# A change to a kernel

A Trainium2 kernel in raw Bass. Each change is traced through the code before it is run; then its result is given, and at the end why.

## The inputs

From the reference program:

~~~python
D_MODEL = 1024
BATCH = 1
SEQ = 256
DEPTH = 2
N_HEADS_A = 8
HEAD_DIM_A = 64
KV_LATENT = 256
IDX_HEADS = 8
IDX_DIM = 64
TOPK_MAX = 256
Q_BLOCK = 128
SSM_D_INNER = 1024
SSM_HEADS = 16
SSM_HEAD_DIM = SSM_D_INNER // SSM_HEADS
SSM_GROUPS = 2
SSM_STATE = 128
SSM_CONV = 4
SSM_CHUNK = 128
SC_WIDTH = D_MODEL
SC_CONV = 3
D_FF = -(-8 * D_MODEL // (3 * 256)) * 256
EPS = 1e-6
A_SIZES = (N_HEADS_A * HEAD_DIM_A, KV_LATENT, IDX_HEADS * IDX_DIM, IDX_DIM, IDX_HEADS)
B_SIZES = (SSM_D_INNER, SSM_D_INNER + 2 * SSM_GROUPS * SSM_STATE, SSM_HEADS)
D_IN_EVEN = sum(A_SIZES) + sum(B_SIZES)
D_OUT_EVEN = N_HEADS_A * HEAD_DIM_A + SSM_D_INNER
DEPTH_2 = 1
NORM_EPS = 1e-6
HG_HEADS = 4
HG_KDIM = 128
HG_VDIM = 128
HG_CHUNK = 64
HG_WIDTH = HG_HEADS * HG_KDIM
ATT_GROUPS = ((128, 1), (512, 4), (2048, 16))
ATT_N_GROUPS = 3
ATT_HEADS_PER_GROUP = 4
ATT_HEAD_DIM = 64
ATT_BLOCK = 128
ATT_WIDTH = ATT_N_GROUPS * ATT_HEADS_PER_GROUP * ATT_HEAD_DIM
PEER_HEADS = 8
def setup_inputs(seed=0):
    out = dict(first_inputs(seed))
    for name, value in second_inputs(seed + 1).items():
        if name != "x":
            out[name + "_2"] = value
    return out
def setup_inputs(seed=0):
    import zlib
    import numpy as np
    out = dict(_drawn_inputs(seed))
    spreads = {}
    factors = {'l0_kv_norm': 4.246,
     'l1_ffn_norm': 2.712,
     'norm1_g_2': 2.761,
     'hg_norm_g_2': 13.186,
     'hg_lb_logits_2': 43.493,
     'q_norm_g_2': 6.319,
     'k_norm_g_2': 25.147,
     'norm2_g_2': 24.288}
    for name, (base, spread) in spreads.items():
        noise = np.random.default_rng([zlib.crc32(name.encode()), seed]).standard_normal(out[name].shape)
        drawn = base * np.exp(spread * noise) if base else spread * noise
        out[name] = __import__('jax').numpy.asarray(drawn.astype(out[name].dtype))
    for name, factor in factors.items():
        out[name] = (out[name] * factor).astype(out[name].dtype)
    return out
~~~

## The kernel

This version passes the check below. Parts that the changes do not touch are left out, as marked.

~~~python
from contextlib import ExitStack
import concourse.bass as bass
import numpy as np
from concourse import mybir
ALU = mybir.AluOpType
ACT = mybir.ActivationFunctionType
AX = mybir.AxisListType
F32 = mybir.dt.float32
F32R = mybir.dt.float32r
U32 = mybir.dt.uint32
P = 128
S = 256
NT = S // P
D = 1024
# ... lines 15 to 18 left out
UNIT = 1024
SLOTS = 4
# ... lines 21 to 23 left out
H_A, DH_A, KV = 8, 64, 256
# ... lines 25 to 32 left out
PEER_H, PEER_K, NKEYS = 8, 16, 128
GATED = 56
EARLY = NKEYS - GATED
BUILD_ITERS = 2
BUILD_UNITS = GATED // BUILD_ITERS
PICKED = 32
T = S - PICKED
LANES = P // PICKED
FETCH = 3
# ... lines 42 to 73 left out
        self.name, self.iters, self.units, self.first = name, iters, units, first
# ... lines 75 to 79 left out
def stream_phases():
# ... lines 81 to 92 left out
    out += [("peer_early0", EARLY // 4 - 1, 4), ("peer_early1", 1, 4), ("peer_build", BUILD_ITERS, BUILD_UNITS),
            ("peer_late", EARLY // 4, 4), ("peer_rest", GATED // 4, 4)]
    phases, first = {}, 0
    for name, iters, units in out:
        phases[name] = Phase(name, iters, units, first)
        first += iters * units
    return phases, first
# ... lines 100 to 103 left out
def bank_turns():
# ... lines 105 to 157 left out
    norm(6)
    out += [("rb6", 2, 1)]
    out += [("pq0", 0, 2), ("pq1", 1, 2)]
    out += [(f"ps{j}", j % 4, 1) for j in range(8)]
    out += [(f"early{q}", 4 + q, EARLY // 4) for q in range(4)]
# ... lines 163 to 170 stand in the diff
def count_turns():
    used, full, at = [0] * 8, [0] * 8, {}
    for name, bank, iters in bank_turns():
        at[name] = (bank, used[bank], full[bank])
        used[bank] += iters
# ... lines 176 to 179 left out
def build(nc, stream, x, vec, row, row2, kv_w, br_w, key_w, u_rows, v_rows, gain_row, spill, out):
# ... lines 181 to 185 left out
    with ctx:
        ring = sb("ring", [P, SLOTS, UNIT])
        X = sb("X", [P, NT, D])
# ... lines 189 to 219 left out
        RB = XN[:, 1, 2 * P:2 * P + S]
# ... lines 221 to 224 left out
        banks01 = ctx.enter_context(nc.psum_tensor("banks0_and_1", [P, 1024], F32))
        psum = [banks01[:, 0:512], banks01[:, 512:1024]]
        psum += [ctx.enter_context(nc.psum_tensor(f"bank{b}", [P, 512], F32)) for b in range(2, 8)]
        class Plan:
            def __init__(self, at=0):
                self.at = at
            def take(self, size, split=None, **k):
                v = arena[:, self.at:self.at + size]
                self.at += size
                assert self.at <= ARENA, self.at
                return v.rearrange(split, **k) if split else v
# ... lines 236 to 244 left out
        SC = a.take(NT * S, "p (n f) -> p n f", n=NT)
# ... lines 246 to 271 left out
        ST = b.take(3 * 512, "p (n f) -> p n f", n=3)
# ... lines 273 to 296 left out
        TS = c.take(NT * 128, "p (n h c) -> p n h c", n=NT, h=PEER_H)
        PU = c.take(NT * 128, "p (n f) -> p n f", n=NT)
        PF = c.take(2 * 128, "p (k f) -> p k f", k=2)
        SEL = c.take(NT * 3 * P, "p (n w c) -> p n w c", n=NT, w=3)
# ... lines 301 to 304 left out
        fetched = arena[:, NKEYS * T + D:NKEYS * T + (1 + FETCH) * D].rearrange("p (b f) -> p b f", b=FETCH)
# ... lines 306 to 325 left out
        loaded = [sem(f"unit_in_slot{s}") for s in range(SLOTS)]
        split = [sem(f"unit_of_slot{s}_split") for s in range(SLOTS)]
# ... lines 328 to 332 left out
        vector_chain = sem("vector_chain")
# ... lines 334 to 337 left out
        def ev(name):
            if name not in events:
                events[name] = sem(name)
            return events[name]
# ... lines 342 to 345 left out
        def slot(phase, e):
            return (PHASES[phase].first + e) % SLOTS
        def turn_of(phase, e, i=0, more=0):
            p = PHASES[phase]
            return (p.first + e) // SLOTS + more if isinstance(i, int) and i == 0 else \
                i * (p.units // SLOTS) + ((p.first + e) // SLOTS + more)
# ... lines 352 to 359 left out
        def half_slot(phase, e, k):
            return (2 * (PHASES[phase].first + e) + k) % HSLOTS
# ... lines 362 to 382 left out
        class Chain:
            def __init__(self, eng, semaphore):
                self.eng, self.sem, self.n, self.i, self.start = eng, semaphore, 0, 0, 0
            def __call__(self, ins):
                ins.then_inc(self.sem, 1)
# ... lines 388 to 391 left out
            def leave(self, iters):
                assert self.n - self.start == self.per, (self.n - self.start, self.per)
                self.n += self.per * (iters - 1)
                self.i = 0
        def over_chunks(eng, name, chunks, m, up, body, chain=None, per=0, second=None):
# ... lines 397 to 417 left out
        per_head = lambda v, n: v.unsqueeze(2).broadcast_to([P, n, SSM_P])
# ... lines 419 to 423 left out
            return v.rearrange("p (n f) -> p n f", f=head_group(i)[2])
        DIL_WIDTHS = [GROUPS * P * (i % NT + 1) for i in range(NT * 4)]
        block = ctx.enter_context(nc.Block())
        @block.sync
        def _(sp):
# ... lines 429 to 440 stand in the diff
                for g in range(LANES):
                    lanes = slice(g * PICKED, (g + 1) * PICKED)
                    sp.dma_start(pick_index[lanes, :], index_u[last_tokens, lanes]).then_inc(ev("pick_index_in"), 16)
                    sp.dma_start(pick_gate[lanes, :], SEL[last_tokens, 1, 2, lanes]).then_inc(ev("pick_gate_in"), 16)
            def spill_one(n):
                sp.wait_ge(*read_out(f"build{n % 3}", n // 3))
                sp.dma_start(spill[n], stage[:, n % STAGED, :]) \
                    .then_inc(ev(f"spilled{n % STAGED}"), 16)
            def back_one(n):
                sp.dma_start(back[:, n % BACK, :], spill[n]).then_inc(ev(f"back{n % BACK}_in"), 16)
            for p in PHASES.values():
                if p.iters == 1:
                    for e in range(p.units):
                        if p.first + e >= SLOTS:
                            sp.wait_ge(split[slot(p.name, e)], turn_of(p.name, e))
                        sp.dma_start(ring[:, slot(p.name, e), :], stream[p.first + e]) \
# ... lines 457 to 462 stand in the diff
                        sp.wait_ge(split[slot(p.name, e)], turn_of(p.name, e, i))
                        sp.dma_start(ring[:, slot(p.name, e), :], stream[p.first + n]) \
                            .then_inc(loaded[slot(p.name, e)], 16)
                        if n >= SPILL_LAG:
                            spill_one(n - SPILL_LAG)
                    for n in range(GATED - SPILL_LAG, GATED):
                        spill_late.append(n)
                elif p.name == "peer_rest":
                    for n in range(GATED):
                        i, e = n // 4, n % 4
                        sp.wait_ge(split[slot(p.name, e)], turn_of(p.name, e, i))
                        sp.dma_start(ring[:, slot(p.name, e), :], stream[p.first + n]) \
                            .then_inc(loaded[slot(p.name, e)], 16)
                        if n > SLOTS and n - SLOTS + BACK - 1 < GATED:
                            sp.wait_ge(ev("reweighed"), n - SLOTS)
                            back_one(n - SLOTS + BACK - 1)
                elif p.name == "peer_late":
                    for n in range(EARLY):
                        i, e = n // 4, n % 4
                        sp.wait_ge(split[slot(p.name, e)], turn_of(p.name, e, i))
                        sp.dma_start(ring[:, slot(p.name, e), :], stream[p.first + n]) \
                            .then_inc(loaded[slot(p.name, e)], 16)
                        if spill_late:
                            spill_one(spill_late.pop(0))
                        if n == EARLY - BACK - 2:
                            for b in range(STAGED):
                                sp.wait_ge(ev(f"spilled{b}"), 16 * loop_turns(GATED, STAGED, b))
                            sp.wait_ge(*full("G3", GROUPS_OF_4 // 4 - 1))
                        if EARLY - BACK - 2 <= n < EARLY - 2:
                            back_one(n - (EARLY - BACK - 2))
                else:
                    with sp.Fori(0, p.iters) as i:
                        for e in range(p.units):
                            sp.wait_ge(split[slot(p.name, e)], turn_of(p.name, e, i))
# ... lines 497 to 504 stand in the diff
                t, h = k // 2, k % 2
                sp.wait_ge(ev("rows_added"), n + 1)
                sp.dma_start(out[t * P:(t + 1) * P, h * HALF:(h + 1) * HALF],
                             X[:, t, h * HALF:(h + 1) * HALF]).then_inc(stored, 16)
            sp.wait_ge(stored, 16 * 4)
        @block.gpsimd
        def _(pool):
# ... lines 512 to 515 left out
            pool.dma_start(rows[:], row.partition_broadcast(P)).then_inc(ev("rows_loaded"), 16)
# ... lines 517 to 531 left out
            def split_unit(phase, e, i=0):
                for k in range(2):
                    hs = half_slot(phase, e, k)
                    pool.wait_ge(*half_rounded(phase, e, i, k))
                    nc.gpsimd.tensor_tensor(w_lo[:, hs, :], ring[:, slot(phase, e), k * HALF:(k + 1) * HALF],
                                            w_hi[:, hs, :].bitcast(F32), ALU.subtract) \
                        .then_inc(split[slot(phase, e)] if k else first_split, 1)
            def fetch(s):
                if s == 0:
                    pool.wait_ge(ev("copies_made"), 1)
                    pool.wait_ge(ev("pick_index_in"), 16 * LANES)
                if s >= FETCH:
                    pool.wait_ge(ev("pick_used"), s - FETCH + 1)
                k = s % PICKED
                nc.gpsimd.indirect_dma_start(fetched[:, s % FETCH, :], None, (u_rows if s < PICKED else v_rows),
                                             bass.IndirectOffsetOnAxis(pick_index[:, k:k + 1], 0)) \
                    .then_inc(ev(f"fetched{s % FETCH}"), 16)
            def make_selector():
                pool.wait_ge(ev("copies_made"), 1)
                chain(nc.gpsimd.memset(selector[:], 0.0))
                into = selector[:, P - PICKED:P]
                for g in range(LANES):
                    chain(nc.gpsimd.tensor_tensor(into, into, ident[:, g * PICKED:(g + 1) * PICKED], ALU.add))
                pool.sem_inc(ev("selector_made"), 1)
            for p in PHASES.values():
                if p.name in ("peer_late", "peer_rest"):
                    continue
                if p.name == "peer_build":
# ... lines 560 to 569 stand in the diff
                            begun += 1
                    make_selector()
                    for s in range(begun, 2 * PICKED):
                        fetch(s)
                elif p.iters == 1:
                    for e in range(p.units):
                        split_unit(p.name, e)
# ... lines 577 to 579 left out
                else:
                    with pool.Fori(0, p.iters) as i:
                        for e in range(p.units):
                            split_unit(p.name, e, i)
                if p.name == "l0_feature":
                    pool.dma_start(final_gain, row2.partition_broadcast(P)).then_inc(ev("final_gain_loaded"), 16)
# ... lines 586 to 589 left out
        def _(pe):
# ... lines 591 to 596 left out
            def norm(n):
# ... lines 598 to 600 left out
                for j in range(4):
# ... lines 602 to 604 left out
                    transposes(f"hT{n}_{j}", [X[:, t, cc * P:(cc + 1) * P] for cc in (2 * j, 2 * j + 1)
# ... lines 606 to 617 left out
            def feature(dst, phase, e, i=0, after=None, between=None):
                for half in range(2):
                    pe.wait_ge(*half_split(phase, e, i, half))
                    for c in range(4):
# ... lines 622 to 624 left out
                        elif after is not None and k % 2 == 0:
                            pe.wait_ge(*read_out(f"hT{after}_{k // 2}"))
                        last = passes(dst, weights(phase, e, half, slice(c * P, (c + 1) * P)),
# ... lines 628 to 1119 left out
            def experts():
# ... lines 1121 to 1131 left out
                for j in range(8):
                    t, h0, half = j // 4, 4 * (j % 4 // 2), slice(64 * (j % 2), 64 * (j % 2) + 64)
# ... lines 1134 to 1140 left out
                    pe.wait_ge(*read_out(f"hT6_{j}"))
                for phase, at in (("peer_early0", 0), ("peer_early1", PHASES["peer_early0"].iters)):
                    with pe.Fori(0, PHASES[phase].iters) as i:
                        for q in range(4):
                            pe.wait_ge(*before_turn(f"early{q}", i + at))
                            feature_apart(bank(f"early{q}"), phase, q, i, n=T)
                    if at == 0:
                        for t in range(NT):
                            pe.wait_ge(ev("chosen"), t + 1)
                            pe.wait_ge(*before_turn(f"sel{t}"))
                            transposes(f"sel{t}", [SEL[:, t, w, :] for w in range(3)])
                def scatter(g, i):
                    j = i * BUILD_GROUPS + g
                    name = f"G{j % 4}"
                    pe.wait_ge(*before_turn(name, j // 4))
                    pe.wait_ge(ev("one_hot"), j + 1)
                    for n in range(4):
# ... lines 1158 to 1160 left out
                for i in range(BUILD_ITERS):
                    for g in range(BUILD_GROUPS):
# ... lines 1163 to 1165 left out
                        feature_apart(bank(f"build{c % 3}"), "peer_build", g, i, n=T)
                def late_unit(n):
                    phase, at = ("peer_late", n) if n < EARLY else ("peer_rest", n - EARLY)
                    pe.wait_ge(ev("late_act"), n + 1)
                    for half in range(2):
                        pe.wait_ge(*half_split(phase, at % 4, at // 4, half))
                        for c in range(4):
                            k = 4 * half + c
                            high, low = weights(phase, at % 4, half, slice(c * P, (c + 1) * P))
                            dst = bank(f"acc6_{k}")
                            if n == 0:
                                pe.wait_ge(*before_turn(f"acc6_{k}"))
# ... lines 1178 to 1188 left out
                pe.wait_ge(ev("pick_used"), 2 * PICKED)
                for half in range(2):
                    cols = slice(half * HALF, (half + 1) * HALF)
                    first, second = f"picked_rows{half}", f"picked_rows{2 + half}"
                    pe.wait_ge(ev("by_feature"), 2 * half + 2)
                    mm(bank(second)[:], selector[:], expert_sum[:, cols], start=True, stop=False, skip_group_check=True)
                    for c in range(4):
                        k, at = 4 * half + c, slice(c * P, (c + 1) * P)
                        pe.wait_ge(ev("by_feature"), k + 1)
                        last = nc.tensor.transpose(bank(first)[:, at], by_feature[:, k, 0:P], ident[:])
# ... lines 1199 to 1216 left out
        def _(act):
# ... lines 1218 to 1226 left out
            def follow(phase, e, i=0, halves=range(2)):
                at = PHASES[phase].first + e + AHEAD + (i * PHASES[phase].units if isinstance(i, int) else 0)
                if at < NUNITS:
                    round_unit(phase, e + AHEAD, i, halves)
# ... lines 1231 to 1233 left out
            def scale_on_diagonal(n):
                act.wait_ge(ev("inverse_rms"), NTH[n] + 1)
                for t in range(NT):
                    ins = A(diag[:, t * P:(t + 1) * P], ident[:], ACT.Copy, scale=stat[:, 6 + t:7 + t])
                ins.then_inc(ev("diag"), 1)
# ... lines 1239 to 1244 left out
            def norm_final():
                high(5, "final_norm")
                for t in range(NT):
                    A(XN[:, t, :], X[:, t, :], ACT.Square, accum_out=gstat[:, t:t + 1]).then_inc(ev("final_ssq"), 1)
                follow("l2_token", 0)
                for t in range(NT):
                    act.wait_ge(ev("x_final"), t + 1)
                    act.wait_ge(ev("final_ssq"), t + 1)
                    A(XN[:, t, :], X[:, t, :], ACT.Square, accum_out=gstat[:, 2 + t:3 + t]).then_inc(ev("final_ssq"), 1)
# ... lines 1254 to 1267 left out
            def square(t):
                A(XN[:, t, :], X[:, t, :], ACT.Square, accum_out=stat[:, t:t + 1]).then_inc(ev("ssq"), 1)
# ... lines 1270 to 1282 left out
            def mixer0():
# ... lines 1284 to 1338 left out
                def attend(i):
# ... lines 1340 to 1342 left out
                    if i < HEAD_GROUPS:
                        t, heads, w = head_group(i)
                        act.wait_ge(ev("dsa_max"), i + 1)
                        for n, h in enumerate(heads):
                            v = LG0[:, i % 2, n * w:(n + 1) * w]
                            k = 4 * (i % 2) + n
                            ins = A(v, v, ACT.Exp, bias=att[:, k:k + 1], accum_out=sums[:, t * H_A + h:t * H_A + h + 1])
                        ins.then_inc(ev("dsa_weights"), 1)
# ... lines 1351 to 1417 left out
                def turned(j):
                    act.wait_ge(*full(f"yT{j}"))
                    for c in range(2):
                        ins = A(h_hi[:, (4 + 2 * j + c) % 8, :], bank(f"yT{j}")[:, c * S:(c + 1) * S], ACT.Copy,
                                scale=vcol("ssm_norm", 2 * j + c))
                    ins.then_inc(ev("yT_high"), 1)
# ... lines 1424 to 1584 left out
            def experts():
# ... lines 1586 to 1596 left out
                for j in range(8):
                    if j < 4:
                        act.wait_ge(ev("h_scaled"), j + 1)
# ... lines 1600 to 1608 left out
                before_last = 4 * PHASES["peer_early0"].iters
                for u in range(EARLY):
                    phase, at = ("peer_early0", u) if u < before_last else ("peer_early1", u - before_last)
# ... lines 1612 to 1621 left out
                    for t, after in enumerate((32, 58)):
                        if u == after:
                            act.wait_ge(ev("top_diff"), t + 1)
                            A(TS[:, t, :, :], TS[:, t, :, :], ACT.Exp,
                              scale=stat[:, 6 + t:7 + t]).then_inc(ev("top_exp"), 1)
# ... lines 1627 to 1632 left out
                activated(EARLY - 1)
# ... lines 1634 to 1637 left out
                act.wait_ge(ev("pick_index_in"), 16 * LANES)
                act.wait_ge(ev("pick_gate_in"), 16 * LANES)
                for n in range(GROUPS_OF_4):
                    i, g = n // BUILD_GROUPS, n % BUILD_GROUPS
                    act.wait_ge(*full(f"G{n % 4}", n // 4))
# ... lines 1643 to 1653 stand in the diff
                    A(stage[:, n % STAGED, :], bank(f"build{n % 3}")[:, T:2 * T], ACT.Copy).then_inc(ev("build_low"), 1)
                    if n:
                        staged(n - 1)
                staged(GATED - 1)
                def late_half(n, half):
                    if n < NKEYS:
                        phase, at = ("peer_late", n) if n < EARLY else ("peer_rest", n - EARLY)
                        round_unit(phase, at % 4, at // 4, (half,))
                def late_step(n):
                    phase, at = ("peer_late", n) if n < EARLY else ("peer_rest", n - EARLY)
                    nxt = n + 1
                    act.wait_ge(*(unit_used(phase, at % 4 - 1, at // 4) if at else
                                  unit_used("peer_build", BUILD_UNITS - 1, BUILD_ITERS - 1) if n == 0 else
                                  unit_used("peer_late", 3, EARLY // 4 - 1)))
                    if nxt >= EARLY:
                        act.wait_ge(ev("reweighed"), nxt - EARLY + 1)
                    A(A_hi[:, nxt % 2, 0:T], chunk(GATED + nxt if nxt < EARLY else nxt - EARLY),
# ... lines 1671 to 1674 left out
                for n in range(NKEYS - 1):
                    late_step(n)
                    if n == PICK_UNITS[PICKED - 21] + 1:
                        act.wait_ge(ev("pick_used"), PICKED)
                        A(pick_act, pick_act, ACT.Gelu).then_inc(ev("pick_gelu"), 1)
                for k in range(KC):
                    act.wait_ge(ev("features_summed"), k + 1)
                    A(by_feature[:, k, :], bank(f"acc6_{k}")[:, 0:T], ACT.Copy).then_inc(ev("features_copied"), 1)
# ... lines 1683 to 1707 left out
        def _(dve):
            V = nc.vector
            chain = Chain(dve, vector_chain)
            def low_part(n, gain, nth):
                for j in range(4):
                    dve.wait_ge(ev("h_high"), 4 * (nth - 1) + j + 1)
                    for c in range(2):
                        ins = V.scalar_tensor_tensor(h_lo[:, 2 * j + c, :], bank(f"hT{n}_{j}")[:, c * S:(c + 1) * S],
                                                     vcol(gain, 2 * j + c), h_hi[:, 2 * j + c, :].bitcast(F32),
                                                     ALU.mult, ALU.subtract)
                    ins.then_inc(*((ev("query_low"), 1) if n == 6 else frees(f"hT{n}_{j}")))
            def norm_final(nth):
                low_part(5, "final_norm", nth)
                dve.wait_ge(ev("final_gain_loaded"), 16)
                for t in range(NT):
                    dve.wait_ge(ev("final_ssq"), NT)
                    V.tensor_tensor(X[:, t, :], X[:, t, :], final_gain, ALU.mult).then_inc(ev("x_final"), 1)
# ... lines 1725 to 1739 left out
                for t in range(NT):
                    ins = V.tensor_scalar(diag[:, t * P:(t + 1) * P], ident[:], stat[:, 6 + t:7 + t], None, ALU.mult)
                ins.then_inc(ev("diag"), 1)
            def norm_late(n, gain, nth):
# ... lines 1744 to 1747 left out
                V.reciprocal(stat[:, 6:8], stat[:, 4:6]).then_inc(ev("inverse_rms"), 1)
# ... lines 1749 to 1755 left out
            def rescaled(n, gain):
                dve.wait_ge(ev("query_low"), 4)
                for j in range(4):
                    for c in range(2):
                        v = bank(f"hT{n}_{j}")[:, c * S:(c + 1) * S]
                        ins = V.scalar_tensor_tensor(v, v, vcol(gain, 2 * j + c), RB, ALU.mult, ALU.mult)
                    ins.then_inc(ev("h_scaled"), 1)
# ... lines 1763 to 1767 left out
            def add_to_residual(n, phase, e, i=0):
                for h in range(2):
                    dve.wait_ge(halves_used, number(phase, e, i, 2, h + 1))
                    for t in range(NT):
                        cols = slice(h * 512, (h + 1) * 512)
                        k = 2 * t + h
                        if n in SCALED_SUMS:
                            V.scalar_tensor_tensor(X[:, t, cols], bank(f"acc{n}_{k}")[:], stat[:, 6 + t:7 + t],
                                                   X[:, t, cols], ALU.mult, ALU.add).then_inc(*frees(f"acc{n}_{k}"))
# ... lines 1777 to 1779 left out
            def attention_step(name, i, lg, widths, parts, output):
                n = len(widths)
                if i < n:
                    if i >= 2:
                        dve.wait_ge(*full(f"{name}_pT{i - 2}_{(widths[i - 2] + 511) // 512 - 1}"))
                    for bk, segments in enumerate(parts(i)):
                        dve.wait_ge(*full(f"{name}_s{i}_{bk}"))
                        for at, to, w, scale, mask in segments:
                            ins = V.scalar_tensor_tensor(lg[:, i % 2, to:to + w], bank(f"{name}_s{i}_{bk}")[:, at:at + w],
                                                         scale, mask, ALU.mult, ALU.add)
                        ins.then_inc(*frees(f"{name}_s{i}_{bk}"))
# ... lines 1791 to 1801 left out
            def mixer0():
# ... lines 1803 to 1827 left out
                def scores(t):
                    w = (t + 1) * P
                    for j, (t1, heads, name) in enumerate(INDEX_BANKS):
# ... lines 1831 to 1833 left out
                        for n, h in enumerate(heads):
                            v = bank(name)[:, n * w:(n + 1) * w]
                            if h == 0:
                                ins = V.tensor_scalar(SC[:, t, 0:w], v, small[:, t, h:h + 1], None, ALU.mult)
                            else:
                                ins = V.scalar_tensor_tensor(SC[:, t, 0:w], v, small[:, t, h:h + 1], SC[:, t, 0:w],
# ... lines 1840 to 1842 left out
                        ins.then_inc(*frees(name))
# ... lines 1844 to 1912 left out
                def segments(i):
                    t, q = i // 4, i % 4
                    dve.wait_ge(*full(f"ab{i}"))
                    for h in range(4):
                        col, v = 96 + t * 16 + q * 4 + h, bank(f"ab{i}")[:, h * P:(h + 1) * P]
                        ins = V.tensor_scalar(v, v, dts[:, col:col + 1], 0.0, ALU.subtract, ALU.min)
                    ins.then_inc(ev("segments"), 1)
# ... lines 1920 to 1963 left out
                def low_gated(j):
                    dve.wait_ge(ev("yT_high"), j + 1)
                    for c in range(2):
                        to = (4 + 2 * j + c) % 8
                        ins = V.scalar_tensor_tensor(h_lo[:, to, :], bank(f"yT{j}")[:, c * S:(c + 1) * S],
                                                     vcol("ssm_norm", 2 * j + c), h_hi[:, to, :].bitcast(F32),
                                                     ALU.mult, ALU.subtract)
                    ins.then_inc(*frees(f"yT{j}"))
                CONVS = {1: (0,), 2: (1,), 4: (2,), 5: (3, 4)}
                for u in range(12):
# ... lines 1974 to 1997 left out
                    if u == 10:
                        dve.wait_ge(*full("cb"))
                        V.tensor_tensor(CBM, bank("cb")[:].rearrange("p (c s) -> p c s", s=P),
                                        tri.unsqueeze(1).broadcast_to([P, 4, P]), ALU.mult).then_inc(*frees("cb"))
# ... lines 2002 to 2086 left out
            def mixer2():
# ... lines 2088 to 2149 left out
                for j in range(2):
                    dve.wait_ge(*full(f"A{j}"))
                    V.tensor_tensor(HA[:, 4 * j:4 * j + 4, :], bank(f"A{j}")[:].rearrange("p (n f) -> p n f", f=P),
                                    hgmask.unsqueeze(1).broadcast_to([P, 4, P]), ALU.mult).then_inc(*frees(f"A{j}"))
# ... lines 2154 to 2163 left out
                for n in (1, 2):
                    dve.wait_ge(*read_out(f"kv{n - 1}"))
                    dve.wait_ge(*full(f"kv{n}"))
                    for h in range(HG_H):
                        cols = slice(h * P, (h + 1) * P)
                        ins = V.scalar_tensor_tensor(ST[:, n, cols], ST[:, n - 1, cols],
                                                     lbt[:, 32 + 4 * h + n:33 + 4 * h + n], bank(f"kv{n}")[:, cols],
                                                     ALU.mult, ALU.add)
                    ins.then_inc(*frees(f"kv{n}"))
                dve.wait_ge(*full("ssqq"))
                for t in range(NT):
                    ins = V.tensor_scalar(qn[:, 12 * t:12 * t + 12], bank("ssqq")[:, 12 * t:12 * t + 12],
                                          stat[:, 4 + t:5 + t], None, ALU.mult)
                ins.then_inc(*frees("ssqq"))
# ... lines 2178 to 2180 left out
                chain(V.reciprocal(qn[:], qn[:]))
# ... lines 2182 to 2200 left out
                for i in range(NT * 4 + 2):
# ... lines 2202 to 2215 left out
                    if i in (2, 3):
                        half = slice((i - 2) * 512, (i - 1) * 512)
                        dve.wait_ge(ev("hss_rms"), 1)
                        chain(V.reciprocal(HT[:, half], HT[:, half]))
# ... lines 2220 to 2224 left out
                for j in range(4):
                    c2 = slice(2 * j, 2 * j + 2)
# ... lines 2227 to 2238 left out
            def experts():
                chain(V.tensor_copy(iota16, iota128[:, 0:16]))
                emitted = []
                def summed_early(n):
                    for u in range(len(emitted), min(len(emitted) + n, EARLY)):
                        phase, at = ("peer_early0", 0) if u < EARLY - 4 else ("peer_early1", EARLY - 4)
                        dve.wait_ge(*unit_used(phase, u % 4, (u - at) // 4))
                        dve.wait_ge(ev("early_low"), u + 1)
# ... lines 2247 to 2254 stand in the diff
                            at = ((t * PEER_H + h) * 2 + k) * 16
                            idx = I16[:, at:at + 16].bitcast(U32)
                            chain(V.max(v[:, 0:8], s))
                            chain(V.max_index(idx[:, 0:8], v[:, 0:8], s))
                            chain(V.match_replace(PW, v[:, 0:8], s, MARK))
# ... lines 2260 to 2262 left out
                        chain(V.tensor_tensor(CAND.rearrange("p (i j) -> p i j", i=16),
                                              T16[:, t, h, 0, :].unsqueeze(2).broadcast_to([P, 16, 16]),
                                              T16[:, t, h, 1, :].unsqueeze(1).broadcast_to([P, 16, 16]), ALU.add))
                        v, idx = TS[:, t, h, :], PU[:, t, h * 16:(h + 1) * 16].bitcast(U32)
# ... lines 2267 to 2276 left out
                    tops = psum[2][:, 256:256 + PEER_H]
                    chain(V.tensor_copy(tops, TS[:, t, :, 0]))
                    V.tensor_tensor(TS[:, t, :, :], TS[:, t, :, :],
                                    tops.unsqueeze(2).broadcast_to([P, PEER_H, 16]),
# ... lines 2281 to 2285 left out
                    summed_early(1)
                    chain(V.tensor_copy(psum[3][:, 0:256], psum[3][:, 256:512].bitcast(U32)))
                    summed_early(1)
                    chosen = banks01[:].rearrange("p (f a) -> p f a", a=16)
# ... lines 2290 to 2295 stand in the diff
                                                  iota16.unsqueeze(1).broadcast_to([P, 64, 16]), ALU.is_equal))
# ... lines 2297 to 2312 stand in the diff
                for t in range(NT):
                    dve.wait_ge(*read_out(f"sel{t}"))
                iota = bank("iota")[:, 0:P]
                chain(V.tensor_copy(iota, iota128[:]))
                def pick(s):
                    b = fetched[:, s % FETCH, :]
                    k = s % PICKED
                    if s == 0:
                        dve.wait_ge(ev("copies_made"), 1)
                    if s == PICKED:
                        dve.wait_ge(ev("pick_gelu"), 1)
                        dve.wait_ge(ev("pick_gate_in"), 16 * LANES)
                        chain(V.tensor_tensor(pick_weight, pick_act, pick_gate, ALU.mult))
                    dve.wait_ge(ev(f"fetched{s % FETCH}"), 16 * (s // FETCH + 1))
                    if s < PICKED:
                        ins = V.scalar_tensor_tensor(b, b, 1.0, copies, ALU.mult, ALU.mult,
                                                     accum_out=pick_act[:, k:k + 1])
                    elif s == PICKED:
                        dve.wait_ge(ev("pick_used"), PICKED)
                        ins = V.tensor_scalar(expert_sum, b, pick_weight[:, 0:1], None, ALU.mult)
                    else:
                        dve.wait_ge(ev("pick_used"), s)
                        ins = V.scalar_tensor_tensor(expert_sum, b, pick_weight[:, k:k + 1], expert_sum, ALU.mult,
                                                     ALU.add)
                    ins.then_inc(ev("pick_used"), 1)
                def one_hots(n):
# ... lines 2339 to 2345 left out
                    V.tensor_tensor(OH2[:, n % 2, :, :], iota.unsqueeze(1).broadcast_to([P, 4, P]),
                                    second.unsqueeze(2).broadcast_to([P, 4, P]),
# ... lines 2348 to 2355 left out
                def summed_build(n):
                    i, g = n // BUILD_GROUPS, n % BUILD_GROUPS
                    dve.wait_ge(*unit_used("peer_build", g, i))
# ... lines 2359 to 2365 left out
                dve.wait_ge(ev("copies_in"), 16 * (1 + 2 * LANES))
                V.scalar_tensor_tensor(copies, copies, pick_rms, fetched[:, 0, :], ALU.mult,
# ... lines 2368 to 2381 left out
                def split_unit(phase, e, i=0, halves=range(2)):
                    for k in halves:
                        hs = half_slot(phase, e, k)
                        dve.wait_ge(*half_rounded(phase, e, i, k))
                        V.tensor_tensor(w_lo[:, hs, :], ring[:, slot(phase, e), k * HALF:(k + 1) * HALF],
                                        w_hi[:, hs, :].bitcast(F32), ALU.subtract) \
                            .then_inc(split[slot(phase, e)] if k else first_split, 1)
                def low(n):
                    dve.wait_ge(ev("late_high"), n + 1)
                    V.tensor_tensor(A_lo[:, n % 2, 0:T], chunk(GATED + n if n < EARLY else n - EARLY),
                                    A_hi[:, n % 2, 0:T].bitcast(F32), ALU.subtract).then_inc(ev("late_act"), 1)
                def reweigh(c):
                    b = back[:, c % BACK, :]
                    dve.wait_ge(ev(f"back{c % BACK}_in"), 16 * (c // BACK + 1))
                    V.tensor_tensor(G[:, c, :], G[:, c, :], b, ALU.mult).then_inc(ev("reweighed"), 1)
# ... lines 2397 to 2404 stand in the diff
                    if n < NKEYS:
                        phase, at = ("peer_late", n) if n < EARLY else ("peer_rest", n - EARLY)
                        split_unit(phase, at % 4, at // 4, (half,))
                for n in range(NKEYS):
                    if n + 1 < NKEYS:
# ... lines 2410 to 2412 left out
                    if n in (EARLY - 4, EARLY - 3):
                        reweigh(n + 4 - EARLY)
                    if n >= EARLY and n - EARLY + 2 < GATED:
                        reweigh(n - EARLY + 2)
# ... lines 2417 to 2419 left out
                for k in range(KC):
                    dve.wait_ge(ev("features_copied"), k + 1)
                    V.tensor_tensor(by_feature[:, k, :], by_feature[:, k, :], bank(f"acc6_{k}")[:, T:2 * T],
                                    ALU.add).then_inc(ev("by_feature"), 1)
                for n, k in enumerate((0, 2, 1, 3)):
                    t, cols = k // 2, slice(k % 2 * HALF, (k % 2 + 1) * HALF)
                    dve.wait_ge(ev("rows_in_bank"), n + 1)
                    V.tensor_tensor(X[:, t, cols], X[:, t, cols], bank(f"picked_rows{k}")[:],
# ... lines 2428 to 2461 left out
def _layout(a):
    w = a["l0_in_w"]
    q, ckv, iq, ik, iw, z, xbc, dt = np.split(w, np.cumsum([512, 256, 512, 64, 8, 1024, 1536]), axis=1)
# ... lines 2465 to 2469 left out
    hq, hf, hi, hog, aq, ak, av, ga, gb = np.split(
# ... lines 2471 to 2479 left out
    stream = np.concatenate([
# ... lines 2481 to 2516 left out
~~~

## The check

Each version is built for the chip and then run in the instruction-level simulator with its race detector on. The run must end, and the outputs must be finite and agree with the reference within bounds. A version can fail by a data race, a semaphore race, a deadlock, NaN or inf, wrong values, a read of memory that it has not written, or a refusal by the build. The simulator fills memory that was never written with NaN and refuses most reads of bytes that still belong to an earlier tile.

## Change 1, to the kernel above

~~~diff
--- before.py
+++ after.py
@@ -163,8 +163,8 @@
     out += [("sel0", 0, 1), ("sel1", 1, 1), ("iota", 1, 1)]
     out += [(f"G{q}", (0, 2, 3, 7)[q], GROUPS_OF_4 // 4) for q in range(4)]
     out += [(f"build{q}", 4 + q, loop_turns(GATED, 3, q)) for q in range(3)]
-    out += [(f"acc6_{k}", (4, 5, 0, 2, 3, 1, 7, 6)[k], 1) for k in range(8)]
-    out += [(f"picked_rows{k}", (4, 0, 5, 2)[k], 1) for k in range(4)]
+    out += [(f"acc6_{k}", (1, 0, 2, 6, 3, 7, 4, 5)[k], 1) for k in range(8)]
+    out += [(f"picked_rows{k}", (1, 2, 0, 6)[k], 1) for k in range(4)]
     return out
 ANNOUNCED_ELSEWHERE = ("idx", "ckv", "q0", "q1", "xu", "z_", "acc", "ffn0_", "sc_", "ffn1_", "tok", "mix",
                        "gates", "pq", "early", "build", "iota")
@@ -429,12 +429,15 @@
             for t in range(NT):
                 sp.dma_start(X[:, t, :], x[t * P:(t + 1) * P, :]).then_inc(ev("x_loaded"), 16)
             spill_late = []
-            def copy_last_tokens():
-                sp.wait_ge(ev("h_scaled"), 4)
-                sp.dma_start(fetched[:, 0, :], gain_row.partition_broadcast(P)).then_inc(ev("copies_in"), 16)
-                for g in range(LANES):
-                    lanes = slice(g * PICKED, (g + 1) * PICKED)
+            def copy_last_tokens(n):
+                if n == 0:
+                    sp.wait_ge(ev("h_scaled"), 4)
+                    sp.dma_start(fetched[:, 0, :], gain_row.partition_broadcast(P)).then_inc(ev("copies_in"), 16)
+                elif n <= LANES:
+                    lanes = slice((n - 1) * PICKED, n * PICKED)
                     sp.dma_start(copies[lanes, :], X[last_tokens, 1, :]).then_inc(ev("copies_in"), 16)
+                else:
+                    lanes = slice((n - 1 - LANES) * PICKED, (n - LANES) * PICKED)
                     sp.dma_start(pick_rms[lanes, :], stat[last_tokens, 7:8]).then_inc(ev("copies_in"), 16)
             def spread_picks():
                 sp.wait_ge(ev("pick_index"), 1)
@@ -457,6 +460,13 @@
                             .then_inc(loaded[slot(p.name, e)], 16)
                     if p.name == "l0_index":
                         sp.dma_start(kvw, kv_w).then_inc(ev("kv_w_loaded"), 16)
+                elif p.name == "peer_early0":
+                    for u in range(EARLY - 4):
+                        sp.wait_ge(split[slot(p.name, u % 4)], turn_of(p.name, u % 4, u // 4))
+                        sp.dma_start(ring[:, slot(p.name, u % 4), :], stream[p.first + u]) \
+                            .then_inc(loaded[slot(p.name, u % 4)], 16)
+                        if u % 4 == 0 and 0 <= u // 4 - 4 < 1 + 2 * LANES:
+                            copy_last_tokens(u // 4 - 4)
                 elif p.name == "peer_build":
                     for n in range(GATED):
                         i, e = n // BUILD_UNITS, n % BUILD_UNITS
@@ -497,8 +507,6 @@
                             sp.dma_start(ring[:, slot(p.name, e), :],
                                          stream[bass.ds(i * p.units + (p.first + e), 1), :, :]
                                          .rearrange("u p f -> p (u f)")).then_inc(loaded[slot(p.name, e)], 16)
-                if p.name == "peer_early0":
-                    copy_last_tokens()
                 if p.name == "peer_early1":
                     spread_picks()
             for n, k in enumerate((0, 2, 1, 3)):
@@ -560,10 +568,10 @@
                     begun = 0
                     for n in range(GATED):
                         split_unit(p.name, n % BUILD_UNITS, n // BUILD_UNITS)
-                        if n == 1:
-                            for s in range(FETCH):
-                                fetch(s)
-                            begun = FETCH
+                        if n in (1, 3, 5):
+                            assert n == 2 * begun + 1
+                            fetch(begun)
+                            begun += 1
                         if n in FETCH_UNITS:
                             assert FETCH_UNITS[n] == begun
                             fetch(begun)
@@ -1643,11 +1651,11 @@
                     A(G[:, 0:GATED, 4 * n:4 * n + 4],
                       bank(f"G{n % 4}")[:].rearrange("p (t k) -> p k t", t=4)[:, 0:GATED, :],
                       ACT.Copy).then_inc(ev("gates_copied"), 1)
-                    follow("peer_build", g, i)
                     if n == GATED - 1:
                         for q in range(4):
                             act.wait_ge(*read_out(f"G{q}", GROUPS_OF_4 // 4 - 1))
                         A(A_hi[:, 0, 0:T], G[:, GATED, :], ACT.Copy).then_inc(ev("late_high"), 1)
+                    follow("peer_build", g, i)
                     if n >= STAGED:
                         act.wait_ge(ev(f"spilled{n % STAGED}"), 16 * (n // STAGED))
                     act.wait_ge(*unit_used("peer_build", g, i))
@@ -2247,8 +2255,16 @@
                         hidden = bank(f"early{u % 4}")[:, 0:T]
                         V.tensor_tensor(hidden, hidden, chunk(GATED + u), ALU.add).then_inc(ev("early_sum"), 1)
                         emitted.append(u)
+                def normalize(t):
+                    dve.wait_ge(ev("top_exp"), t + 1)
+                    chain(V.tensor_reduce(PF[:, 0, 0:PEER_H], TS[:, t, :, :], AX.X, ALU.add))
+                    chain(V.reciprocal(PF[:, 1, 0:PEER_H], PF[:, 0, 0:PEER_H]))
+                    chain(V.tensor_tensor(SEL[:, t, 2, :].rearrange("p (h c) -> p h c", h=PEER_H), TS[:, t, :, :],
+                                          PF[:, 1, 0:PEER_H].unsqueeze(2).broadcast_to([P, PEER_H, 16]), ALU.mult))
                 for t in range(NT):
                     for h in range(PEER_H):
+                        if t == 1 and h == 2:
+                            normalize(0)
                         for k in range(2):
                             dve.wait_ge(*read_out(f"ps{4 * t + 2 * (h // 4) + k}"))
                             s, v = PS[:, t, h, k, :], T16[:, t, h, k, :]
@@ -2290,6 +2306,8 @@
                     dve.wait_ge(ev("keys_as_floats"), t + 1)
                     c4 = chosen.rearrange("p (h c) a -> p h c a", h=4)
                     for k in range(2):
+                        if t == 1 and k == 1:
+                            normalize(1)
                         for n in range(2):
                             chain(V.tensor_tensor(chosen, places[:, k, 64 * n:64 * n + 64].unsqueeze(2)
                                                   .broadcast_to([P, 64, 16]),
@@ -2297,16 +2315,13 @@
                             chain(V.tensor_tensor(c4, c4, IF[:, t, 4 * n:4 * n + 4, k, :].unsqueeze(2)
                                                   .broadcast_to([P, 4, 16, 16]), ALU.mult))
                             summed_early(1)
-                            chain(V.tensor_reduce(SEL[:, t, k, 64 * n:64 * n + 64], chosen, AX.X, ALU.add))
+                            ins = V.tensor_reduce(SEL[:, t, k, 64 * n:64 * n + 64], chosen, AX.X, ALU.add)
+                            if k == 1 and n == 1:
+                                ins.then_inc(ev("chosen"), 1)
+                                dve.wait_ge(ev("chosen"), t + 1)
+                            else:
+                                chain(ins)
                             summed_early(1)
-                for t in range(NT):
-                    dve.wait_ge(ev("top_exp"), t + 1)
-                    chain(V.tensor_reduce(PF[:, 0, 0:PEER_H], TS[:, t, :, :], AX.X, ALU.add))
-                    chain(V.reciprocal(PF[:, 1, 0:PEER_H], PF[:, 0, 0:PEER_H]))
-                    V.tensor_tensor(SEL[:, t, 2, :].rearrange("p (h c) -> p h c", h=PEER_H), TS[:, t, :, :],
-                                    PF[:, 1, 0:PEER_H].unsqueeze(2).broadcast_to([P, PEER_H, 16]),
-                                    ALU.mult).then_inc(ev("chosen"), 1)
-                    dve.wait_ge(ev("chosen"), t + 1)
                 chain(V.scalar_tensor_tensor(index_f, SEL[:, 1, 0, :], float(NKEYS), SEL[:, 1, 1, :], ALU.mult, ALU.add))
                 V.tensor_copy(index_u, index_f).then_inc(ev("pick_index"), 1)
                 assert len(emitted) == EARLY - 4
@@ -2397,8 +2412,9 @@
                 last = PHASES["peer_build"].iters - 1
                 for k in range(2):
                     dve.wait_ge(*half_split("peer_build", BUILD_UNITS - 1, last, k))
-                split_unit("peer_late", 0)
+                split_unit("peer_late", 0, 0, (0,))
                 low(0)
+                split_unit("peer_late", 0, 0, (1,))
                 summed_build(GROUPS_OF_4 - 1)
                 split_unit("peer_late", 1)
                 def split_late(n, half):
~~~

### Trace

1. The diff, hunk by hunk.
 - `bank_turns`: `acc6_k` moves to banks (1,0,2,6,3,7,4,5) and `picked_rows` to (1,2,0,6).
 - `copy_last_tokens(n)` is cut into nine pieces: gain row into `fetched[:, 0, :]`, four DMAs into `copies`, four into `pick_rms`. All increment `copies_in`.
 - SP gets an unrolled branch for `peer_early0`, which calls those pieces; the call after the phase goes.
 - Pool: `fetch(0..2)` move from n = 1 to n = 1, 3, 5.
 - ACT: at n = 55 the `late_high` copy into `A_hi` comes before `follow`.
 - DVE: `normalize(t)` (PF, SEL[:, t, 2, :], `top_exp`) moves into the top-k loop; `chosen` is now incremented by the last `tensor_reduce` of each t.
 - DVE: `split_unit("peer_late", 0)` is cut into halves around `low(0)`.

2. Banks of `acc6`. The G turns use banks 0, 2, 3, 7; build uses 4, 5, 6; `iota` uses 1. Chunk 55 is build1 in bank 5, now `acc6_7`; chunk 54 is build0 in bank 4, `acc6_6`; chunk 53 is build2 in bank 6, `acc6_3`. Can PE's half 0 of late unit 0 wait on something that needs PE later? Its four banks are 1, 0, 2, 6, whose earlier users end before `summed_build(55)`. Bank 5 is needed only at k = 7, and the DVE issues `summed_build(GROUPS_OF_4 - 1)` without waiting on any late matmul that is visible. No cycle is seen.

3. `picked_rows`. Old: rows 0..3 lie on acc6_0, 2, 1, 3. New: bank 1 = acc6_0, 2 = acc6_2, 0 = acc6_1, 6 = acc6_3, the same pairing. For half 0, `second` is bank 0 after `by_feature` >= 2 and `first` is bank 1 after >= 1. For half 1, `second` is bank 6 after >= 4 and `first` is bank 2 after >= 5. Each bank has been read out by then.

4. SP unrolling. EARLY = 128 - 56 = 72, so the phase has 17 trips of 4 = 68 units, and `range(EARLY - 4)` is 68. For u = 0 the slot and turn are those of trip 0; for u = 67 they are e = 3, i = 16. The pieces run at u = 16, 20, ..., 48, n = 0..8; LANES = 4, so n = 1..4 give `copies` lanes and n = 5..8 give `pick_rms` lanes. The total is 9 * 16 = 144, which matches `16 * (1 + 2 * LANES)`. `sp.wait_ge(ev("h_scaled"), 4)` is met by `rescaled`, which precedes the early units on PE (`read_out(f"hT6_{j}")`), so SP cannot block it. Whether the arena bytes of `fetched` and `copies` are still live at u = 16 depends on plan lines left out.

5. Pool. begun = 0, 1, 2 at n = 1, 3, 5 satisfies `n == 2 * begun + 1`. The contents of FETCH_UNITS and the DVE positions of the picks are left out; nothing printed contradicts the spacing.

6. ACT order at n = 55. `late_high` needs the last read-outs of the G banks. The DVE already had to release them before `low(0)`, or the old order would have hung too. `follow` at n = 55 rounds a unit after the build phase, which the G read-outs do not need. The DVE halves keep `first_split` for k = 0 and `split` for k = 1, so counts hold.

7. `normalize` waits: can `top_exp` deadlock? The assertion gives 68 sums in all, 34 per t if both trips call alike. Visible per t are 2 before the gather and 2 for each of four (k, n), so 10; the remaining 24 fit three per head. Then `normalize(0)` at t = 1, h = 2 follows 34 + 6 = 40 sums. ACT emits the first Exp at u = 32, so it can get there. `normalize(1)` follows 34 + 24 + 2 + 4 = 64 sums, and ACT needs u = 58, with `top_diff` issued before it. No cycle. The per-head split is inferred, as those lines are left out.

8. Does PF clobber `places`? The `tensor_copy` into `psum[3][:, 0:256]` is the float form of 2 * 128 places, which suggests `places` lies there; its definition is left out. This stays a side question.

9. Is SEL[:, 0, 2, :] written before PE reads it? `chosen` now reaches 1 at the end of t = 0, before `normalize(0)`. PE waits for 1 only after the 68 early units. Its unit 67 waits `before_turn("early3", 16)`, the release of unit 63, which follows that unit's DVE sum. By step 7's count, that sum comes after the chained `normalize(0)`. Under that count this closes by transitivity.

10. What else did the old position of `chosen` order? The removed loop stood after both gathers, so `chosen` >= 1 meant that all use of `chosen = banks01[:]...` had ended. `banks01` is banks 0 and 1, and `sel0` is turn ("sel0", 0, 1), so in bank 0. PE now runs: units 0..67, then `pe.wait_ge(ev("chosen"), 1)` (already met at the end of t = 0), `before_turn("sel0")`, and transposes into bank 0. The DVE scratch use of `banks01` is not listed as a turn: bank 0's listed turns near there are pq0, ps0, ps4, then sel0. Its operations carry `chain` or, for the last reduce of each t, `chosen`, not a bank release.

11. Can the early units hold PE back long enough? The last four sums of t = 1 (k = 1) are units 64, 65, 66, 67. Unit 66 is summed after the multiply of n = 1, then the last `tensor_reduce` reads banks 0 and 1, then unit 67 is summed. `summed_early` for unit 67 waits `unit_used` of that same unit, so PE's unit 67 cannot depend on it. The last reduce signals `chosen` = 2 and is followed only by that sum. PE waits for neither before `sel0`. Hence no path orders the `sel0` transposes after the last reduce, whatever ACT's lookahead. This rests only on the assertion of 68 and on the last printed `summed_early(1)`.

12. Consequence. PE writes bank 0 while the DVE may still write and read it as gather scratch for t = 1. The Trainium skill's PSUM page says TensorE writes and VectorE accesses to one bank and quadrant must be kept apart by semaphores, or they collide with wrong data. `sel1` in bank 1 waits `chosen` >= 2, so only `sel0` is exposed.

13. Ranking. The unordered access to bank 0 holds on every schedule as a missing order, and comes before the build, late and row phases. Possible wrong values are its consequence; the hidden arena and fetch tables are lesser doubts. The forecast is a data race between PE's `sel0` transposes and the DVE's t = 1 gather in `banks01`.

Verdict before the run: it fails with a data race (chance of passing: 6 in 100).

### Result

The version failed with a data race.

~~~text
PsumBankConflict: PSUM bank conflict (core 0): PE WRITE(banks0_and_1) and the earlier DVE WRITE(banks0_and_1) both use PSUM bank 0, partitions 0-31, and nothing orders them: the earlier instruction is DVE instruction #1179 and engine PE is only synchronized with DVE instructions through #1169.
Prior Instruction I-17863 : DVE TensorTensor wait:S[vector_chain]>=683 out=[dt.float32@banks0_and_1_set:[[1024, 128], [1, 1024]]] in=[dt.float32@banks0_and_1_set:[[1024, 128], [1, 1024]], dt.float32@arena_set+7696:[[32768, 128], [32, 4], [0, 16], [1, 16]]] op=AluOpType.mult  update:S[vector_chain]++1
Current Instruction I-7558 :  PE Matmult wait:S[bank0_free]>=39 out=[dt.float32@banks0_and_1_set:[[1024, 128], [1, 128]]] in=[dt.float32@ident_set:[[128, 128], [1, 128]], dt.float32@arena_set+9088:[[32768, 128], [1, 128]]] start_tensor_calc=True stop_tensor_calc=True is_transpose=True tile_size=(128, 128) tile_position=(0, 0) 
~~~

## Trying a fix

Steps 10 to 12 found it. #1169 is unit 63's sum, the last that PE knows through `before_turn`; #1179 is the multiply for t = 1, k = 1, n = 1 in `banks01`; I-7558 is a `sel0` transpose. PE must wait for `chosen` at NT.

~~~diff
--- before.py
+++ after.py
@@ -1155,5 +1155,5 @@
                     if at == 0:
                         for t in range(NT):
-                            pe.wait_ge(ev("chosen"), t + 1)
+                            pe.wait_ge(ev("chosen"), NT)
                             pe.wait_ge(*before_turn(f"sel{t}"))
                             transposes(f"sel{t}", [SEL[:, t, w, :] for w in range(3)])
~~~

The second `chosen` increment sits on the last reduce over `banks01`, behind the chained gather and both `normalize` calls, so it orders all scratch use and all of SEL before `sel0`. It needs early sums only through unit 66, which PE has issued before waiting, so no cycle arises. The moved early DMAs into the arena and the new late order, partly unprinted, may hide a second fault; passing still seems likelier. Chance of passing: 80 in 100.

The patched version passed the check.

The run confirms that waiting for `NT` cures the race in the simulator; the patched version was not run on a chip. Nothing else of the change is undone. It gives up `sel0` transposes during the last t = 1 gather, an order that the shared bank 0 requires. The try states "#1169 is unit 63's sum" as a fact, but it is only likely: the early bank's release stands in left-out lines. The moved hunks passed together, and none was tested alone.

## Why change 1 failed

In the passing kernel both `chosen` increments came from the loop after both gathers, so `chosen` >= 1 implied that all use of `banks01` as scratch had ended. `bank_turns` does not list that use, so `before_turn("sel0")` never protected it.

The rule is in the Trainium skill's PSUM page: TensorE and VectorE on one bank and quadrant need a semaphore. That page says an overlap raises `PSUM_COLLISION` with wrong or dropped data.

The trace in hindsight. Steps 10 and 11 decided it, and the cause is the real one. Step 11's "followed only by that sum" is false: the `index_f` and `index_u` writes follow too (where `index_f` lies is not printed), and later the copy into `iota` in bank 1, which waits for the `sel` read-outs. The counts of 34 sums per t and 40 before `normalize(0)` rested on left-out lines. The 64 before `normalize(1)` follows from the assertion of 68 and the four printed sums after it, and the gap from #1169 to #1179 fits that. Step 6's "The DVE already had to release them" is a guess, since the release of the G banks is not printed. The patched version passed with the change's bank, fetch and `follow` edits in place, so the doubts of steps 2 to 8 end there for the simulator. The trace named no second fault, and the run showed none.

To carry over. When a semaphore increment moves from after a loop to inside it, check each waiter for what the old place also ordered, here scratch use of a PSUM bank that the turn table does not list.
